# A change to a kernel

A Trainium2 kernel in raw Bass. Each change is traced through the code before it is run; then its result is given, and at the end why.

## The inputs

From the reference program:

~~~python
D_MODEL = 1024
BATCH = 1
SEQ = 256
DEPTH = 1
GRID_W = 64
CTX_LEN = 256
MIX_WIDTH = D_MODEL
POOL_WIDTH = MIX_WIDTH // 2
N_POOL_GROUPS = 4
POOL_GROUP_DIM = POOL_WIDTH // N_POOL_GROUPS
POOL_WINDOWS = (2, 4, 8, 16)
ATTN_WIDTH = MIX_WIDTH - POOL_WIDTH
N_HEADS = 8
HEAD_DIM = ATTN_WIDTH // N_HEADS
NA_KH = 8
NA_KW = 16
NA_QB = 16
NA_KB = 32
NA_NCB = GRID_W // NA_QB
D_FF = 4 * D_MODEL
N_MOD = 6
EPS = 1e-6
CHUNK = 64
A_HEADS = D_MODEL // 128
A_HEAD_DIM = 64
A_LEFT_CHUNKS = 8
A_BAND = A_LEFT_CHUNKS + 1
A_MAX_REL = 128
B_HEADS = D_MODEL // 128
B_Q_LORA = D_MODEL // 4
B_KV_LORA = D_MODEL // 8
B_NOPE = 64
B_ROPE = 32
B_V_DIM = 64
B_QK_DIM = B_NOPE + B_ROPE
ROPE_THETA = 10000.0
Q_BLOCK = 128
A_WIDTH = A_HEADS * A_HEAD_DIM
B_WIDTH = B_HEADS * B_V_DIM
D_MIX = A_WIDTH + B_WIDTH
IN_COLS = 3 * A_WIDTH + B_Q_LORA + B_KV_LORA + B_ROPE
D_FF_2 = ((8 * D_MODEL // 3 + 127) // 128) * 128
NEG_INF = -1e30
_drawn_inputs = setup_inputs
def setup_inputs(seed=0):
    out = dict(first_inputs(seed))
    for name, value in second_inputs(seed + 1).items():
        if name != "x":
            out[name + "_2"] = value
    return out
def setup_inputs(seed=0):
    import zlib
    import numpy as np
    out = dict(_drawn_inputs(seed))
    spreads = {}
    factors = {'rpb': 8.0,
     'ffn1_norm_2': 2.842,
     'mix_norm_2': 4.282,
     'a_q_norm_2': 8.0,
     'a_k_norm_2': 8.0,
     'b_q_lat_norm_2': 8.0,
     'b_kv_lat_norm_2': 6.834,
     'b_q_nope_norm_2': 8.0,
     'b_q_rope_norm_2': 8.0,
     'b_k_nope_norm_2': 8.0,
     'b_k_rope_norm_2': 8.0,
     'ffn2_norm_2': 2.886}
    for name, (base, spread) in spreads.items():
        noise = np.random.default_rng([zlib.crc32(name.encode()), seed]).standard_normal(out[name].shape)
        drawn = base * np.exp(spread * noise) if base else spread * noise
        out[name] = __import__('jax').numpy.asarray(drawn.astype(out[name].dtype))
    for name, factor in factors.items():
        out[name] = (out[name] * factor).astype(out[name].dtype)
    return out
~~~

## The kernel

This version passes the check below. Parts that the changes do not touch are left out, as marked.

~~~python
from contextlib import ExitStack
import numpy as np
import concourse.bass as bass
from concourse import mybir
F32 = mybir.dt.float32
F32R = mybir.dt.float32r
ALU = mybir.AluOpType
ACT = mybir.ActivationFunctionType
AX_X = mybir.AxisListType.X
P = 128
D = 1024
KT = D // P
L = 256
FM = 32
F2 = 22
EPS = 1e-6
# ... lines 17 to 42 left out
def stream_plan():
# ... lines 44 to 63 left out
    def ffn(a):
        for what, f in mlp_order(F2, FFN_LAG):
            if what == "up" and f < 2:
                s.extend((a + "_rows", 2 * f + j, 1024, "H") for j in range(2))
            elif what == "up":
                s.append((a + "_gate", f - 2, 1024, "H"))
                s.append((a + "_up", f - 2, 1024, "H"))
            else:
                s.append((a + "_down", f, 1024, "H"))
# ... lines 73 to 82 stand in the diff
def build(nc, t):
    with ExitStack() as ctx:
        def sb(name, shape, dt=F32):
            return ctx.enter_context(nc.sbuf_tensor(name, shape, dt))
        def sem(name):
            return ctx.enter_context(nc.semaphore(name))
# ... lines 89 to 93 left out
        T = sb("T", [P, 2, KT, 512], F32R)
        Th, Tl = T[:, 0], T[:, 1]
# ... lines 96 to 99 left out
        sc = [sb(f"sc{i}", [P, 512]) for i in range(3)]
        PT = [sb(f"PT{i}", [P, 4, L]) for i in range(2)]
        big_at = nc.sbuf_base
        big = sb("big", [P, 11776])
        st = sb("st", [P, 1152])
        ones = sb("ones", [P, P])
        ps = [ctx.enter_context(nc.psum_tensor(f"ps{i}", [P, 512], F32)) for i in range(8)]
        def col(name, a=0, b=None):
            at, n = COLS[name]
            return cols[:, at + a:at + (n if b is None else b)]
        stat_at = [0]
        def stat(n):
            a = stat_at[0]
            stat_at[0] += n
            assert stat_at[0] <= 1152
            return st[:, a:a + n]
        ident = col("ident")
# ... lines 117 to 123 left out
        NK = 416
# ... lines 125 to 127 left out
        dT = PT[0]
        inv = big[:, 10400:11424].rearrange("p (g w) -> p g w", g=4)
        acc = big[:, 1024:2048]
        flat = [PT[i][:, :, :].rearrange("p a b -> p (a b)") for i in range(2)]
        srcs = [x[:, 0, :], x[:, 1, :], cx[:, 0, :], cx[:, 1, :]]
        dsts = [xn[:, 0, :], xn[:, 1, :], cx[:, 0, :], cx[:, 1, :]]
# ... lines 134 to 140 stand in the diff
            return buf[:, 2 * i:2 * i + 2, :].rearrange("p a b -> p (a b)")
        qTa = big[:, 0:1024].rearrange("p (a b) -> p a b", a=4)
        kTa = big[:, 1024:2048].rearrange("p (a b) -> p a b", a=4)
        Va = big[:, 2048:3072].rearrange("p (a b) -> p a b", a=2)
        qTb = big[:, 3072:5120].rearrange("p (a b) -> p a b", a=8)
        kTb = big[:, 5120:7168].rearrange("p (a b) -> p a b", a=8)
# ... lines 147 to 153 stand in the diff
        sq = [G1[:, 0:512], G1[:, 512:1024]]
        qln = [junk[0][:, 0:384], junk[1][:, 0:384]]
        mask = col("mask").rearrange("p (t w) -> p t w", t=2)
        half, idle = stat(8), stat(1)
# ... lines 158 to 164 stand in the diff
        krn, gq8 = stat(64), stat(1)
        lat_s, lat_v, lat_r = stat(6), stat(6), stat(6)
        qk_s, qk_v, qk_r = ([stat(8) for _ in range(4)] for _ in range(3))
        qh_s, qh_v, qh_r = ([stat(8) for _ in range(4)] for _ in range(3))
        kh_s, kh_v, kh_r = ([stat(4) for _ in range(4)] for _ in range(3))
        plan = stream_plan()
        H = [n for n, c in enumerate(plan) if c[3] == "H"]
# ... lines 172 to 174 left out
        CH = {plan[n][0:2]: h for h, n in enumerate(H)}
# ... lines 176 to 179 left out
        blocks = [(3072 + 2048 * i, 4096 + 2048 * i) for i in range(4)] + [(8192, 9216), (0, 1024), (2048, 10240),
# ... lines 181 to 190 left out
        def lead(h):
            n = h
            while n + 1 < NH and PREV[n + 1] < h:
                n += 1
            return n
# ... lines 196 to 198 left out
        s_cols, s_late, s_x, s_cx, s_inv, s_b1, s_bA, s_g1, s_g2, s_gp, s_out = (
            sem("s_" + n) for n in ("cols", "late", "x", "cx", "inv", "b1", "bA", "g1", "g2", "gp", "out"))
        s_hi, s_lo, s_used, s_msum, s_whole = (sem("s_" + n) for n in ("hi", "lo", "used", "msum", "whole"))
        s_half, s_const, s_silz, s_silu, s_sc1b, s_rowA, s_rowD, s_rowT, s_mod, s_ss1, s_v, s_rs, s_xn = (
            sem("s_" + n) for n in ("half", "const", "silz", "silu", "sc1b", "rowA", "rowD", "rowT", "mod", "ss1", "v",
                                    "rs", "xn"))
        s_xTp, s_xTa, s_Th1, s_T1 = (sem("s_" + n) for n in ("xTp", "xTa", "Th1", "T1"))
        s_uz, s_u, s_q, s_k, s_vv, s_pwz, s_win, s_poolp, s_pTh, s_pTl = (
            sem("s_" + n) for n in ("uz", "u", "q", "k", "vv", "pwz", "win", "poolp", "pTh", "pTl"))
# ... lines 208 to 215 stand in the diff
        s_mra, s_mrd, s_hrP, s_hra, s_hrd, s_ra, s_sum, s_si, s_fd, s_ha, s_hl = (
            sem("s_" + n) for n in ("mra", "mrd", "hrP", "hra", "hrd", "ra", "sum", "si", "fd", "ha", "hl"))
        s_rot, s_gq8, s_latsq, s_latv, s_latr, s_lat, s_lT, s_lTh, s_lTl = (
            sem("s_" + n) for n in ("rot", "gq8", "latsq", "latv", "latr", "lat", "lT", "lTh", "lTl"))
        s_kr, s_qr, s_qksq, s_qks, s_qkv, s_qkr, s_qkn, s_qkT, s_qkTa, s_va = (
            sem("s_" + n) for n in ("kr", "qr", "qksq", "qks", "qkv", "qkr", "qkn", "qkT", "qkTa", "va"))
        s_qhsq, s_qhs, s_qhv, s_qhr, s_qhn, s_khsq, s_khs, s_khv, s_khr, s_khn, s_vb, s_thP, s_thA = (
            sem("s_" + n) for n in ("qhsq", "qhs", "qhv", "qhr", "qhn", "khsq", "khs", "khv", "khr", "khn", "vb", "thP",
                                    "thA"))
# ... lines 225 to 233 stand in the diff
        QB, KB, VB, LB = [4, 5], [6, 7], [4, 5], [6, 7]
        AHEAD_B = [[4, 5], [4, 5], LB, [4, 5]]
# ... lines 236 to 247 stand in the diff
            return 12 + 2 * (b - 2) + i + 1
        def rs_at(b, i, which):
# ... lines 250 to 264 left out
        def xt(k, off, i):
            return (Th[:, k, off + i * P:off + (i + 1) * P], Tl[:, k, off + i * P:off + (i + 1) * P])
# ... lines 267 to 273 left out
        def bias2(h, i, n):
            j = 8 * i + h
            return arena[:, j * L:j * L + n] if h < 8 else mask[:, i, 0:n]
        def pairs(u):
            return u.rearrange("p (j c) -> p j c", c=2)
        def twice(u):
            return u.unsqueeze(2).broadcast_to([P, u.shape[1], 2])
        def wide(u, heads, c0):
            v = u[:, :, c0:c0 + 16]
            return v.broadcast_to([P, 8, 16]) if heads == 1 else v
        block = ctx.enter_context(nc.Block())
        @block.sync
# ... lines 286 to 292 stand in the diff
                if n == CH_AT["w_in_q", 0]:
                    e.dma_start(cx, t["ctx"].rearrange("(i p) d -> p i d", p=P)).then_inc(s_cx, 16)
                    e.dma_start(big[:, 10400:11424], t["invcnt"].partition_broadcast(P)).then_inc(s_inv, 16)
# ... lines 296 to 330 left out
        def _(e):
# ... lines 332 to 346 left out
            def rotate(i, src, cos, sin, heads, dst, s, n0):
                a, b = (u[:, 0:heads, :] for u in rab)
                e.tensor_tensor(a, src, cos[:, i, :].unsqueeze(1).broadcast_to([P, heads, 32]), ALU.mult).then_inc(s, 1)
                e.tensor_tensor(b, src, sin[:, i, :].unsqueeze(1).broadcast_to([P, heads, 32]), ALU.mult).then_inc(s, 1)
                e.wait_ge(s, n0 + 2)
                e.tensor_tensor(dst[:, :, 64:80], wide(a, heads, 0), wide(b, heads, 16), ALU.subtract).then_inc(s, 1)
                e.tensor_tensor(dst[:, :, 80:96], wide(b, heads, 0), wide(a, heads, 16), ALU.add).then_inc(s, 1)
                e.wait_ge(s, n0 + 4)
# ... lines 355 to 357 left out
            e.tensor_tensor(lat_r, lat_v, half[:, 0:6], ALU.pow).then_inc(s_latr, 1)
            e.wait_ge(s_rot, 4)
# ... lines 360 to 374 stand in the diff
            scales(3)
            for i in range(2):
# ... lines 377 to 380 left out
        def _(e):
            split_at = [0]
            def split(upto):
                while split_at[0] <= min(upto, NH - 1):
                    h = split_at[0]
                    n, w = H[h], plan[H[h]][2]
                    e.wait_ge(s_raw[n % RAW], lands(n))
                    if PREV[h] >= 0:
                        e.wait_ge(s_used, PREV[h] + 1)
# ... lines 390 to 396 stand in the diff
                        e.wait_ge(s_pv, 16)
                    e.activation(HI[SLOT[h]][:, 0:w], raw[n % RAW][:, 0:w], ACT.Copy).then_inc(s_hi, 1)
                    split_at[0] += 1
# ... lines 400 to 408 left out
            def load_table(fn):
                e.wait_ge(s_half, 1)
                if tables[0]:
                    e.wait_ge(s_table, tables[0])
                tables[0] += 1
                e.activation(idle, half[:, 0:1], fn).then_inc(s_table, 1)
# ... lines 415 to 487 left out
            def near_attention():
                for n in range(11):
# ... lines 490 to 495 left out
                    if n < 8:
                        for hh in range(2):
# ... lines 498 to 500 left out
                            e.activation(u, u, ACT.Exp, bias=nsm[:, j:j + 1], scale=-1.0,
                                         accum_out=nsr[:, j:j + 1]).then_inc(s_nexp, 1)
                    m = n - 1
                    if 0 <= m < 8:
# ... lines 505 to 509 left out
                        e.activation(PT1[2 * m % 4], ps[2][:, :], ACT.Copy).then_inc(s_npa, 1)
# ... lines 511 to 513 left out
                        split(CH["w_out", n - 3])
# ... lines 515 to 541 stand in the diff
                    e.wait_ge(s_xadd, x_n(b, i, n))
# ... lines 543 to 555 left out
            def turned(b, i, k0, k1):
                gain, banks, here = GAIN[b], TURN_B[b][i], slice(i * P, (i + 1) * P)
                for k in range(k0, k1):
                    src = ps[banks[k % 4]][:, 0:P]
# ... lines 560 to 663 left out
            for i in range(2):
                for n, (c0, c1) in enumerate(((0, 256), (256, 384), (384, 416))):
                    if 3 * i + n >= 2:
                        e.wait_ge(s_latsq, 3 * i + n - 1)
                    e.activation(sq[(3 * i + n) % 2][:, 0:c1 - c0], ps[LB[i]][:, c0:c1], ACT.Square,
                                 accum_out=lat_s[:, 3 * i + n:3 * i + n + 1]).then_inc(s_latsq, 1)
            for j in range(4):
                split(lead(CH["w_in2_q", j]))
            for c, g in ((0, col("g_ql", 0, 1)), (1, col("g_ql", 1, 2)), (2, col("g_kvl"))):
                e.wait_ge(s_lT, c + 1)
                e.activation(Th[:, c, L:], ps[c][:, 0:L], ACT.Copy, scale=g).then_inc(s_lTh, 1)
            def qk_squares(p, banks, h):
# ... lines 676 to 682 stand in the diff
            def qk_turned(p, banks, dst, g):
                for i in range(2):
                    e.wait_ge(s_qkT, 2 * p + i + 1)
                    e.activation(dst[:, :, i * P:(i + 1) * P], ps[banks[i]][:, :].rearrange("p (a q) -> p a q", a=4),
# ... lines 687 to 748 stand in the diff
            swiglu(2, "ffn2")
            split(NH - 1)
            for i in range(2):
                if i == 0:
                    e.wait_ge(s_part, 5)
                else:
                    e.wait_ge(s_used, NH)
# ... lines 756 to 761 left out
        def _(e):
# ... lines 763 to 777 left out
            def split(upto):
                while split_at[0] <= min(upto, NH - 1):
                    h = split_at[0]
                    n, w = H[h], plan[H[h]][2]
                    while sum_at[0] < len(M) and M[sum_at[0]] < n:
                        sum_mod()
                    e.wait_ge(s_hi, h + 1)
                    e.tensor_tensor(LO[SLOT[h]][:, 0:w], raw[n % RAW][:, 0:w], HI[SLOT[h]][:, 0:w],
                                    ALU.subtract).then_inc(s_lo, 1)
                    split_at[0] += 1
# ... lines 788 to 930 left out
            e.scalar_tensor_tensor(out=A2, in0=sc2, scalar=1.0, in1=col("g_mlp"), op0=ALU.add,
                                   op1=ALU.mult).then_inc(s_A2, 1)
# ... lines 933 to 975 stand in the diff
                e.wait_ge(squares, count)
                e.tensor_scalar(bv[:, q:q + 1], bs[:, 2 * q:2 * q + 1], bs[:, 2 * q + 1:2 * q + 2], EPS, ALU.add,
                                ALU.add).then_inc(s_v, 1)
# ... lines 979 to 1129 left out
            def qk_scales(p):
                for i in range(2):
                    m = 2 * p + i
                    e.wait_ge(s_qksq, m + 1)
                    e.tensor_reduce(qk_s[m], sq[i][:, :].rearrange("p (h d) -> p h d", h=8), AX_X,
                                    ALU.add).then_inc(s_qks, 1)
                    e.wait_ge(s_qks, m + 1)
                    e.tensor_scalar(qk_v[m], qk_s[m], 1 / 64, EPS, ALU.mult, ALU.add).then_inc(s_qkv, 1)
            def qk_scaled(p, banks):
                for i in range(2):
                    m = 2 * p + i
                    e.wait_ge(s_qkr, m + 1)
                    if p:
                        e.wait_ge(s_qkT, i + 1)
                    e.tensor_tensor(qn[i].rearrange("p (h d) -> p h d", h=8),
                                    ps[banks[i]][:, :].rearrange("p (h d) -> p h d", h=8),
                                    qk_r[m].unsqueeze(2).broadcast_to([P, 8, 64]), ALU.mult).then_inc(s_qkn, 1)
            def q_sums(i, n):
                m = 2 * i + n
                o = sq[m % 2][:, 0:384].rearrange("p (h d) -> p h d", h=4)
                s, v = qh_s[m], qh_v[m]
                e.wait_ge(s_qhsq, m + 1)
                e.tensor_reduce(s[:, 0:4], o[:, :, 0:64], AX_X, ALU.add).then_inc(s_qhs, 1)
                e.tensor_reduce(s[:, 4:8], o[:, :, 64:96], AX_X, ALU.add).then_inc(s_qhs, 1)
                e.wait_ge(s_qhs, 2 * m + 2)
                e.tensor_scalar(v[:, 0:4], s[:, 0:4], 1 / 64, EPS, ALU.mult, ALU.add).then_inc(s_qhv, 1)
                e.tensor_scalar(v[:, 4:8], s[:, 4:8], 1 / 32, EPS, ALU.mult, ALU.add).then_inc(s_qhv, 1)
            def q_scaled(i, n):
                m = 2 * i + n
                r, src = qh_r[m], ps[FB[i][n]][:, 0:384].rearrange("p (h d) -> p h d", h=4)
# ... lines 1160 to 1209 stand in the diff
            h = boundary(3)
            swiglu(2, "ffn2")
# ... lines 1212 to 1229 left out
        def _(e):
# ... lines 1231 to 1373 left out
            def near_attention():
                e.wait_ge(s_mcol, 1)
                for n in range(10):
# ... lines 1377 to 1407 left out
                    if 0 <= m < 8:
# ... lines 1409 to 1416 left out
                        for c, v in ((0, 2), (1, 3), (2, i), (3, 1 - i)):
                            r = slice(e0, e0 + 32) if c == 3 else slice(0, P)
                            for hh in range(2):
                                hd = 2 * hp + hh
                                mm = e.matmul(ps[6][64 * hh:64 * hh + 64, m % 4 * P:m % 4 * P + P],
# ... lines 1422 to 1434 left out
                for k in (2, 3):
                    out_first("w_out", k)
# ... lines 1437 to 1481 stand in the diff
                tstat(CH[name, k], ACCB, lhs, 512, k == 0, k == 7).then_inc(s_used, 1)
            def out_first(name, k):
                return tstat(CH[name, k], [ACCB[0]], [[xt(k, L, 0)]], 512, k == 0, k == 7)
            def out_second(name, k):
                tstat(CH[name, k], [ACCB[1]], [[xt(k, L, 1)]], 512, k == 0, k == 7).then_inc(s_used, 1)
# ... lines 1487 to 1602 left out
            def by_row(name, banks, js):
                for j in js:
                    lhs = [[xt(2 * j + i, 0, 0), xt(2 * j + i, 0, 1)] for i in range(2)]
                    tstat(CH[name, j], [[b] for b in banks], lhs, 512, j == 0, j == 3).then_inc(s_used, 1)
            def qk_turned(p, banks):
                for i in range(2):
                    e.wait_ge(s_qkn, 2 * p + i + 1)
                    for a in range(4):
                        m = e.transpose(ps[banks[i]][:, a * P:(a + 1) * P], qn[i][:, a * P:(a + 1) * P], ident)
                    m.then_inc(s_qkT, 1)
            by_row("w_in2_q", QB, range(4))
            e.wait_ge(s_lat, 6)
            for c in range(3):
# ... lines 1616 to 1671 stand in the diff
            second(0)
# ... lines 1673 to 1777 left out
~~~

## The check

Each version is built for the chip and then run in the instruction-level simulator with its race detector on. The run must end, and the outputs must be finite and agree with the reference within bounds. A version can fail by a data race, a semaphore race, a deadlock, NaN or inf, wrong values, a read of memory that it has not written, or a refusal by the build. The simulator fills memory that was never written with NaN and refuses most reads of bytes that still belong to an earlier tile. The race detector takes semaphore waits and drains, with what follows from them, as order. Queue order serves between TensorE's matmuls and transposes, except in the row-tile case below; on another engine it does not order a compute instruction's write after an earlier compute instruction's read, whatever the distance. It also counts as data races, when nothing orders them, two engines on one PSUM bank and 32-partition quadrant, reads included; two matmuls from different row tiles of one tiling mode into one bank and quadrant; and two Pool instructions in which different Q7 cores both read or both write the same 16 partitions, the cores being counted from each operand's start partition. A wait on an engine's compute instruction covers its earlier compute instructions. Most reads of SBUF or PSUM bytes last written under another tensor's name are refused, padding included.

## Change 1, to the kernel above

~~~diff
--- before.py
+++ after.py
@@ -73,10 +73,8 @@
     ffn("ffn1")
     s.extend(("w_in2_l", j, 832, "H") for j in range(4))
     s.extend(("w_in2_q", j, 1024, "H") for j in range(4))
-    s.extend(("w_in2_k", j, 1024, "H") for j in range(4))
-    s.extend(("w_uq", j, 768, "H") for j in range(2))
-    s.extend(("w_in2_v", j, 1024, "H") for j in range(4))
-    s.append(("w_ukv", 0, 1024, "H"))
+    k, v = ([("w_in2_" + name, j, 1024, "H") for j in range(4)] for name in "kv")
+    s += k[0:1] + [("w_uq", j, 768, "H") for j in range(2)] + k[1:] + v[0:2] + [("w_ukv", 0, 1024, "H")] + v[2:]
     s.extend(("w_out2", k, 1024, "H") for k in range(8))
     ffn("ffn2")
     return s
@@ -134,7 +132,6 @@
         junk = [PT[1][:, 2 * i:2 * i + 2, :].rearrange("p a b -> p (a b)") for i in range(2)]
         bufs1 = [s[:, 0:NK] for s in sc] + [big[:, 8960 + NK * n:8960 + NK * (n + 1)] for n in range(3)]
         PT1 = [flat[n // 2][:, n % 2 * 512:n % 2 * 512 + 512] for n in range(4)]
-        bufs2 = [sc[n % 3][:, L * (n // 3):L * (n // 3 + 1)] for n in range(6)]
         fbuf = [PT[0][:, i, :] for i in range(4)]
         rbuf = [PT[1][:, i, :] for i in range(4)]
         def rows_of(buf, i):
@@ -147,7 +144,7 @@
         Vb = big[:, 7168:8192].rearrange("p (a b) -> p a b", a=2)
         qf = big[:, 8192:9728].rearrange("p (t h d) -> p t h d", t=2, h=8)
         kf = big[:, 9728:11264].rearrange("p (t h d) -> p t h d", t=2, h=8)
-        ropet = big[:, 11264:11520].rearrange("p (t h d) -> p t h d", t=1, h=8)[:, 0]
+        ropet = [u.rearrange("p (h d) -> p h d", h=8) for u in (big[:, 11264:11520], sc[2][:, 0:256])]
         cq, sq_t, ck, sk = (big[:, 11520 + 64 * i:11520 + 64 * (i + 1)].rearrange("p (t d) -> p t d", t=2)
                             for i in range(4))
         qn = [G2[:, 0:512], G2[:, 512:1024]]
@@ -158,7 +155,7 @@
         ss1, v1, r1 = stat(8), stat(4), stat(4)
         modc, A1, sc1b = stat(16), stat(16), stat(8)
         sh2, sc2, A2 = stat(8), stat(8), stat(8)
-        sm, sr, sri = ([stat(1) for _ in range(32)] for _ in range(3))
+        sm, sr, sri = (stat(32) for _ in range(3))
         nsm, nsr, nsi = stat(16), stat(16), stat(16)
         bs, bv, br = stat(32), stat(16), stat(16)
         rab = [stat(256).rearrange("p (h d) -> p h d", h=8), stat(256).rearrange("p (h d) -> p h d", h=8)]
@@ -208,8 +205,8 @@
         s_mrow, s_G, s_mcol, s_A2 = (sem("s_" + n) for n in ("mrow", "G", "mcol", "A2"))
         s_nsc, s_nadd, s_nexp, s_nrcp, s_nnrm, s_ntr, s_npa, s_npd, s_npv, s_noh, s_nol = (
             sem("s_" + n) for n in ("nsc", "nadd", "nexp", "nrcp", "nnrm", "ntr", "npa", "npd", "npv", "noh", "nol"))
-        s_sc, s_add, s_exp, s_rcp, s_nrm, s_tr, s_pta, s_ptd, s_pv, s_hdh, s_hdl = (
-            sem("s_" + n) for n in ("sc", "add", "exp", "rcp", "nrm", "tr", "pta", "ptd", "pv", "hdh", "hdl"))
+        s_sc0, s_sc, s_add, s_exp, s_rcp, s_nrm, s_tr, s_pt, s_pv, s_hdh, s_hdl = (
+            sem("s_" + n) for n in ("sc0", "sc", "add", "exp", "rcp", "nrm", "tr", "pt", "pv", "hdh", "hdl"))
         s_part, s_sqp, s_gm, s_xadd, s_sqx, s_xnd, s_xna, s_tp, s_tTh, s_tfa, s_tfd, s_tTl, s_ahead = (
             sem("s_" + n) for n in ("part", "sqp", "gm", "xadd", "sqx", "xnd", "xna", "tp", "tTh", "tfa", "tfd",
                                     "tTl", "ahead"))
@@ -225,9 +222,8 @@
         s_fm, s_fa, s_fv = (sem("s_" + n) for n in ("fm", "fa", "fv"))
         s_table = sem("s_table")
         WIN = [3, 7, 12, 18]
-        ATT = dict(n=32, tiles=(128, 256), heads=16, bufs=bufs2)
-        LAG = 4
-        SB = [4, 5]
+        STEPS = 16
+        SB, TURN, OUT = [6, 7], 4, 5
         ROT = [4, 5, 6, 7]
         FB = [[0, 1], [2, 3]]
         ACCB = [[0, 1], [2, 3]]
@@ -236,12 +232,10 @@
         TURN_B = [[[0, 1, 6, 7], [0, 1, 2, 3]], [[0, 1, 6, 7], [0, 1, 2, 3]], [[0, 1, 4, 5], [0, 1, 2, 3]],
                   [[0, 1, 6, 7], [0, 1, 2, 3]]]
         N_AHEAD = [512, 512, 416, 512]
-        def by_dve(m):
-            return m % 3 == 2
-        def pta_n(m):
-            return (m + 1) - (m + 1) // 3
-        def ptd_n(m):
-            return (m + 1) // 3
+        OUT_SPLIT = [6, 7, 8, 9, 10, 11, 12, 13]
+        def step(n):
+            pair, i = divmod(n, 2)
+            return pair, i, i + 1, sc[n % 3][:, 0:2 * P * (i + 1)].rearrange("p (h k) -> p h k", h=2)
         def rs_n(b, i, which):
             if b < 2:
                 return 4 + 4 * b + 2 * i + which + 1
@@ -286,7 +280,7 @@
         def _(e):
             row = t["rows"]
             e.dma_start(cols[:, 0:EARLY], t["cols"][:, 0:EARLY]).then_inc(s_cols, 16)
-            n_g1, n_gp3, n_bA = H[16], H[CH["ffn1_gate", 0]] + 8, H[CH["w_uq", 0]]
+            n_g1, n_gp3, n_bA = H[16], H[CH["ffn1_gate", 0]] + 8, H[CH["w_in2_k", 2]]
             for n, (name, j, w, kind) in enumerate(plan):
                 if n == 0:
                     e.dma_start(x[:, :, :], t["x"].rearrange("(i p) d -> p i d", p=P)).then_inc(s_x, 16)
@@ -360,15 +354,21 @@
             for i in range(2):
                 e.wait_ge(s_lat, 3 * i + 3)
                 rotate(i, krn[:, 32 * i:32 * i + 32].unsqueeze(1), ck, sk, 1, kf[:, i], s_kr, 4 * i)
-            for m in range(4):
+            def qk_roots(m):
                 e.wait_ge(s_qkv, m + 1)
                 e.tensor_tensor(qk_r[m], qk_v[m], half[:, 0:8], ALU.pow).then_inc(s_qkr, 1)
+            def q_rotated(i):
+                e.wait_ge(s_qhn, 4 * i + 4)
+                rotate(i, ropet[i], cq, sq_t, 8, qf[:, i], s_qr, 4 * i)
+            qk_roots(0)
+            qk_roots(1)
             for m in range(4):
                 e.wait_ge(s_qhv, 2 * m + 2)
                 e.tensor_tensor(qh_r[m], qh_v[m], half[:, 0:8], ALU.pow).then_inc(s_qhr, 1)
-            for i in range(2):
-                e.wait_ge(s_qhn, 4 * i + 4)
-                rotate(i, ropet, cq, sq_t, 8, qf[:, i], s_qr, 4 * i)
+            q_rotated(0)
+            qk_roots(2)
+            qk_roots(3)
+            q_rotated(1)
             for m in range(4):
                 e.wait_ge(s_khv, m + 1)
                 e.tensor_tensor(kh_r[m], kh_v[m], half[:, 0:4], ALU.pow).then_inc(s_khr, 1)
@@ -390,7 +390,7 @@
                     if h == EXT2:
                         e.wait_ge(s_thP, 8)
                     if h == EXT2 + 1:
-                        e.wait_ge(s_sc, 16)
+                        e.wait_ge(s_sc, 8)
                     if h == EXT2 + 2:
                         e.wait_ge(s_pv, 8)
                     if h == EXT2 + 3:
@@ -515,27 +515,24 @@
             near_attention()
             split(CH["w_out", 7])
             def attention(fill):
-                A = ATT
-                nb = len(A["bufs"])
-                for n in range(A["n"] + LAG + 1):
-                    m = n - LAG
-                    if 0 <= m < A["n"] and not by_dve(m):
-                        hd, i = divmod(m, 2)
-                        nt = A["tiles"][i] // P
+                for n in range(STEPS + 3):
+                    m = n - 2
+                    if 0 <= m < STEPS:
+                        w = 2 * P * step(m)[2]
                         e.wait_ge(s_tr, m + 1)
-                        if hd >= 2:
-                            e.wait_ge(s_pv, hd - 1)
-                        e.activation(PT[hd % 2][:, 0:nt, i * P:(i + 1) * P],
-                                     ps[6][:, 0:nt * P].rearrange("p (c q) -> p c q", c=nt), ACT.Copy).then_inc(s_pta, 1)
-                    m = n - LAG - 1
-                    if m >= 0 and m % 4 == 3:
-                        hd = m // 2
-                        e.wait_ge(s_pv, hd + 1)
-                        e.activation(Th[:, hd // 2, L:], ps[7][:, 0:L], ACT.Copy).then_inc(s_hdh, 1)
-                    if n < A["n"]:
-                        u = A["bufs"][n % nb][:, 0:A["tiles"][n % 2]]
-                        e.wait_ge(s_add, n + 1)
-                        e.activation(u, u, ACT.Exp, bias=sm[n], scale=-1.0, accum_out=sr[n]).then_inc(s_exp, 1)
+                        if m >= 4:
+                            e.wait_ge(s_pv, m - 3)
+                        e.activation(PT1[m % 4][:, 0:w], ps[TURN][:, 0:w], ACT.Copy).then_inc(s_pt, 1)
+                    if n >= 4 and n % 2 == 0:
+                        pair = n // 2 - 2
+                        e.wait_ge(s_pv, n - 2)
+                        e.activation(Th[:, pair, L:], ps[OUT][:, pair % 2 * L:(pair % 2 + 1) * L], ACT.Copy).then_inc(s_hdh, 1)
+                    if n < STEPS:
+                        for hh in range(2):
+                            j, u = 2 * n + hh, step(n)[3][:, hh, :]
+                            e.wait_ge(s_add, j + 1)
+                            e.activation(u, u, ACT.Exp, bias=sm[:, j:j + 1], scale=-1.0,
+                                         accum_out=sr[:, j:j + 1]).then_inc(s_exp, 1)
                     fill(n)
             def scale_squares(b, i):
                 for n in range(2):
@@ -676,7 +673,7 @@
                 e.wait_ge(s_used, h + 1)
                 for i in range(2):
                     if p:
-                        e.wait_ge(s_qks, i + 1)
+                        e.wait_ge(s_qhs, 8)
                     else:
                         e.wait_ge(s_latsq, 6)
                     e.activation(sq[i][:, :], ps[banks[i]][:, :], ACT.Square).then_inc(s_qksq, 1)
@@ -687,62 +684,64 @@
                                  ACT.Copy, scale=g).then_inc(s_qkTa, 1)
             def q_squares(i, n):
                 m = 2 * i + n
-                e.wait_ge(s_qks, 4)
+                e.wait_ge(s_used, CH["w_uq", 1] + 1)
+                e.wait_ge(s_qks, 2)
                 if m >= 2:
                     e.wait_ge(s_qhs, 2 * (m - 2) + 2)
                 e.activation(sq[m % 2][:, 0:384], ps[FB[i][n]][:, 0:384], ACT.Square).then_inc(s_qhsq, 1)
-            qk_squares(0, QB, CH["w_in2_q", 3])
-            for j in range(4):
-                split(lead(CH["w_in2_k", j]))
-            load_table(ACT.Exp)
-            e.wait_ge(s_gq8, 1)
-            qk_turned(0, QB, qTa, gq8)
-            qk_squares(1, KB, CH["w_in2_k", 3])
-            split(lead(CH["w_uq", 1]))
-            split(lead(CH["w_in2_v", 0]))
-            e.wait_ge(s_used, CH["w_uq", 1] + 1)
-            q_squares(0, 0)
-            q_squares(0, 1)
-            split(lead(CH["w_in2_v", 1]))
-            qk_turned(1, KB, kTa, col("g_ak"))
-            q_squares(1, 0)
-            q_squares(1, 1)
-            split(lead(CH["w_in2_v", 3]))
-            e.wait_ge(s_used, CH["w_in2_v", 3] + 1)
-            for i in range(2):
-                e.activation(Va[:, i, :], ps[VB[i]][:, :], ACT.Copy).then_inc(s_va, 1)
-            split(lead(CH["w_in2_v", 3] + 1))
+            def k_squares(m):
+                i, c = divmod(m, 2)
+                src = ps[FB[i][c]][:, :].rearrange("p (h d) -> p h d", h=4)
+                e.wait_ge(s_used, CH["w_ukv", 0] + 1)
+                if m >= 2:
+                    e.wait_ge(s_khs, m - 1)
+                else:
+                    e.wait_ge(s_qks, 4)
+                e.activation(sq[m % 2][:, 0:256].rearrange("p (h d) -> p h d", h=4), src[:, :, 0:64],
+                             ACT.Square).then_inc(s_khsq, 1)
+                e.activation(Vb[:, i, c * 256:(c + 1) * 256].rearrange("p (h d) -> p h d", h=4), src[:, :, 64:128],
+                             ACT.Copy).then_inc(s_vb, 1)
             def heads_turned(dst, g, n0, m):
                 i, n = divmod(m, 2)
                 e.wait_ge(s_thP, n0 + m + 1)
                 e.activation(dst[0:96, 4 * n:4 * n + 4, i * P:(i + 1) * P],
                              ps[FB[i][n]][0:96, :].rearrange("p (h q) -> p h q", h=4), ACT.Copy,
                              scale=cols[0:96, COLS[g][0]:COLS[g][0] + 1]).then_inc(s_thA, 1)
+            qk_squares(0, QB, CH["w_in2_q", 3])
+            split(lead(CH["w_in2_k", 0]))
+            split(lead(CH["w_uq", 0]))
+            load_table(ACT.Exp)
+            split(lead(CH["w_uq", 1]))
+            for m in range(4):
+                q_squares(*divmod(m, 2))
+            split(lead(CH["w_in2_k", 1]))
+            split(lead(CH["w_in2_k", 2]))
+            e.wait_ge(s_gq8, 1)
+            qk_turned(0, QB, qTa, gq8)
+            split(lead(CH["w_in2_k", 3]))
+            qk_squares(1, KB, CH["w_in2_k", 3])
+            split(lead(CH["w_in2_v", 0]))
+            split(lead(CH["w_in2_v", 1]))
+            k_squares(0)
+            k_squares(1)
+            qk_turned(1, KB, kTa, col("g_ak"))
+            k_squares(2)
+            k_squares(3)
             def fill2(n):
-                for m, at in enumerate((2, 3, 5, 6)):
-                    if n == at:
-                        heads_turned(qTb, "g_bq", 0, m)
-                if n == 7:
-                    split(lead(CH["w_ukv", 0]))
-                for m in range(4):
-                    i, c = divmod(m, 2)
-                    if n == 9 + m:
-                        src = ps[FB[i][c]][:, :].rearrange("p (h d) -> p h d", h=4)
-                        e.wait_ge(s_used, CH["w_ukv", 0] + 1)
-                        if m >= 2:
-                            e.wait_ge(s_khs, m - 1)
-                        else:
-                            e.wait_ge(s_qhs, 2 * (m + 2) + 2)
-                        e.activation(sq[m % 2][:, 0:256].rearrange("p (h d) -> p h d", h=4), src[:, :, 0:64],
-                                     ACT.Square).then_inc(s_khsq, 1)
-                        e.activation(Vb[:, i, c * 256:(c + 1) * 256].rearrange("p (h d) -> p h d", h=4),
-                                     src[:, :, 64:128], ACT.Copy).then_inc(s_vb, 1)
-                    if n == 11 + m:
-                        heads_turned(kTb, "g_bk", 4, m)
-                for at, k in ((17, 4), (19, 5), (21, 6), (25, 7)):
+                if n == 1:
+                    e.wait_ge(s_used, CH["w_in2_v", 3] + 1)
+                    for i in range(2):
+                        e.activation(Va[:, i, :], ps[VB[i]][:, :], ACT.Copy).then_inc(s_va, 1)
+                if 2 <= n < 4:
+                    heads_turned(kTb, "g_bk", 0, 2 * n - 4)
+                    heads_turned(kTb, "g_bk", 0, 2 * n - 3)
+                if 4 <= n < 6:
+                    heads_turned(qTb, "g_bq", 4, 2 * n - 8)
+                    heads_turned(qTb, "g_bq", 4, 2 * n - 7)
+                for k, at in enumerate(OUT_SPLIT):
                     if n == at:
                         split(CH["w_out2", k])
-                if n == 32:
+                if n == STEPS:
                     load_table(ACT.Silu)
             attention(fill2)
             h = boundary(3)
@@ -933,43 +932,35 @@
             mod_row_full(0, G1, s_g1, 16)
             split(CH["w_out", 7])
             def attention(fill):
-                A = ATT
-                nb = len(A["bufs"])
-                for n in range(A["n"] + LAG + 1):
-                    m = n - LAG
-                    if 0 <= m < A["n"] and by_dve(m):
-                        hd, i = divmod(m, 2)
-                        nt = A["tiles"][i] // P
-                        e.wait_ge(s_tr, m + 1)
-                        if hd >= 2:
-                            e.wait_ge(s_pv, hd - 1)
-                        e.tensor_copy(PT[hd % 2][:, 0:nt, i * P:(i + 1) * P],
-                                      ps[6][:, 0:nt * P].rearrange("p (c q) -> p c q", c=nt)).then_inc(s_ptd, 1)
-                    m = n - LAG - 1
-                    if m >= 0 and m % 4 == 3:
-                        k = m // 4
-                        e.wait_ge(s_hdh, k + 1)
-                        e.tensor_tensor(Tl[:, k, L:], ps[7][:, 0:L], Th[:, k, L:], ALU.subtract).then_inc(s_hdl, 1)
-                    if n < A["n"]:
-                        hd, i = divmod(n, 2)
-                        w = A["tiles"][i]
-                        u = A["bufs"][n % nb][:, 0:w]
-                        scale = 1.0 if hd < 8 else float(96 ** -0.5)
+                for n in range(STEPS + 3):
+                    if n < STEPS:
+                        pair, i, blocks, u = step(n)
+                        w = P * blocks
+                        scale = 1.0 if pair < 4 else float(96 ** -0.5)
                         e.wait_ge(s_sc, n + 1)
-                        if n >= nb:
-                            e.wait_ge(s_tr, n - nb + 1)
+                        if n >= 3:
+                            e.wait_ge(s_tr, n - 2)
                         if n == 0:
                             e.wait_ge(s_bA, 16)
-                        e.tensor_tensor_reduce(out=u, in0=ps[SB[n % 2]][:, 0:w], in1=bias2(hd, i, w), scale=-scale,
-                                               scalar=3e38, op0=ALU.add, op1=ALU.min,
-                                               accum_out=sm[n]).then_inc(s_add, 1)
+                        if n == 2:
+                            e.wait_ge(s_qr, 8)
+                        for hh in range(2):
+                            j = 2 * n + hh
+                            e.tensor_tensor_reduce(out=u[:, hh, :], in0=ps[SB[n % 2]][:, hh * w:(hh + 1) * w],
+                                                   in1=bias2(2 * pair + hh, i, w), scale=-scale, scalar=3e38, op0=ALU.add,
+                                                   op1=ALU.min, accum_out=sm[:, j:j + 1]).then_inc(s_add, 1)
                     m = n - 1
-                    if 0 <= m < A["n"]:
-                        u = A["bufs"][m % nb][:, 0:A["tiles"][m % 2]]
-                        e.wait_ge(s_exp, m + 1)
-                        e.reciprocal(sri[m], sr[m]).then_inc(s_rcp, 1)
+                    if 0 <= m < STEPS:
+                        u, r = step(m)[3], sri[:, 2 * m:2 * m + 2]
+                        e.wait_ge(s_exp, 2 * m + 2)
+                        e.reciprocal(r, sr[:, 2 * m:2 * m + 2]).then_inc(s_rcp, 1)
                         e.wait_ge(s_rcp, m + 1)
-                        e.tensor_scalar(u, u, sri[m], None, ALU.mult).then_inc(s_nrm, 1)
+                        e.tensor_tensor(u, u, r.unsqueeze(2).broadcast_to([P, 2, u.shape[2]]), ALU.mult).then_inc(s_nrm, 1)
+                    if n >= 4 and n % 2 == 0:
+                        pair = n // 2 - 2
+                        e.wait_ge(s_hdh, pair + 1)
+                        e.tensor_tensor(Tl[:, pair, L:], ps[OUT][:, pair % 2 * L:(pair % 2 + 1) * L], Th[:, pair, L:],
+                                        ALU.subtract).then_inc(s_hdl, 1)
                     fill(n)
             def sum_of_squares(b, i, which, squares, count):
                 q = rs_at(b, i, which)
@@ -1160,50 +1151,48 @@
                 e.wait_ge(s_qhr, m + 1)
                 e.tensor_tensor(qf[:, i, 4 * n:4 * n + 4, 0:64], src[:, :, 0:64],
                                 r[:, 0:4].unsqueeze(2).broadcast_to([P, 4, 64]), ALU.mult).then_inc(s_qhn, 1)
-                if i:
-                    e.wait_ge(s_qr, 4)
-                e.tensor_tensor(ropet[:, 4 * n:4 * n + 4, :], src[:, :, 64:96],
+                e.tensor_tensor(ropet[i][:, 4 * n:4 * n + 4, :], src[:, :, 64:96],
                                 r[:, 4:8].unsqueeze(2).broadcast_to([P, 4, 32]), ALU.mult).then_inc(s_qhn, 1)
+            def k_sums(m):
+                e.wait_ge(s_khsq, m + 1)
+                e.tensor_reduce(kh_s[m], sq[m % 2][:, 0:256].rearrange("p (h d) -> p h d", h=4), AX_X,
+                                ALU.add).then_inc(s_khs, 1)
+                e.wait_ge(s_khs, m + 1)
+                e.tensor_scalar(kh_v[m], kh_s[m], 1 / 64, EPS, ALU.mult, ALU.add).then_inc(s_khv, 1)
+            def k_scaled(m):
+                i, c = divmod(m, 2)
+                e.wait_ge(s_khr, m + 1)
+                e.wait_ge(s_vb, m + 1)
+                e.tensor_tensor(kf[:, i, 4 * c:4 * c + 4, 0:64],
+                                ps[FB[i][c]][:, :].rearrange("p (h d) -> p h d", h=4)[:, :, 0:64],
+                                kh_r[m].unsqueeze(2).broadcast_to([P, 4, 64]), ALU.mult).then_inc(s_khn, 1)
             qk_scales(0)
-            for j in range(2):
-                split(lead(CH["w_in2_k", j]))
+            split(lead(CH["w_in2_k", 0]))
+            split(lead(CH["w_uq", 0]))
             qk_scaled(0, QB)
-            for j in range(2, 4):
-                split(lead(CH["w_in2_k", j]))
-            qk_scales(1)
             split(lead(CH["w_uq", 1]))
-            split(lead(CH["w_in2_v", 0]))
-            qk_scaled(1, KB)
-            q_sums(0, 0)
-            q_sums(0, 1)
-            split(lead(CH["w_in2_v", 1]))
-            q_sums(1, 0)
-            q_sums(1, 1)
-            split(lead(CH["w_in2_v", 2]))
+            for m in range(4):
+                q_sums(*divmod(m, 2))
+            split(lead(CH["w_in2_k", 1]))
             q_scaled(0, 0)
             q_scaled(0, 1)
-            split(lead(CH["w_in2_v", 3]))
-            split(lead(CH["w_in2_v", 3] + 1))
+            split(lead(CH["w_in2_k", 2]))
+            q_scaled(1, 0)
+            q_scaled(1, 1)
+            split(lead(CH["w_in2_k", 3]))
+            qk_scales(1)
+            split(lead(CH["w_in2_v", 0]))
+            split(lead(CH["w_in2_v", 1]))
+            qk_scaled(1, KB)
+            k_sums(0)
+            k_sums(1)
+            k_sums(2)
+            k_sums(3)
             def fill2(n):
-                if n < 2:
-                    q_scaled(1, n)
-                if n == 7:
-                    split(lead(CH["w_ukv", 0]))
-                for m in range(4):
-                    i, c = divmod(m, 2)
-                    if n == 9 + m:
-                        e.wait_ge(s_khsq, m + 1)
-                        e.tensor_reduce(kh_s[m], sq[m % 2][:, 0:256].rearrange("p (h d) -> p h d", h=4), AX_X,
-                                        ALU.add).then_inc(s_khs, 1)
-                        e.wait_ge(s_khs, m + 1)
-                        e.tensor_scalar(kh_v[m], kh_s[m], 1 / 64, EPS, ALU.mult, ALU.add).then_inc(s_khv, 1)
-                    if n == 10 + m:
-                        e.wait_ge(s_khr, m + 1)
-                        e.wait_ge(s_vb, m + 1)
-                        e.tensor_tensor(kf[:, i, 4 * c:4 * c + 4, 0:64],
-                                        ps[FB[i][c]][:, :].rearrange("p (h d) -> p h d", h=4)[:, :, 0:64],
-                                        kh_r[m].unsqueeze(2).broadcast_to([P, 4, 64]), ALU.mult).then_inc(s_khn, 1)
-                for at, k in ((17, 4), (19, 5), (21, 6), (25, 7)):
+                if 1 <= n < 3:
+                    k_scaled(2 * n - 2)
+                    k_scaled(2 * n - 1)
+                for k, at in enumerate(OUT_SPLIT):
                     if n == at:
                         split(CH["w_out2", k])
             attention(fill2)
@@ -1437,45 +1426,59 @@
                 for k in (4, 5, 6):
                     e.wait_ge(s_nol, 2 * k - 7)
                     out_first("w_out", k)
-            def attention(score, v_of, fill):
-                A = ATT
-                nn = A["n"]
-                for n in range(nn + LAG + 1):
-                    m = n - LAG
-                    if 0 <= m < nn:
-                        u, nt = A["bufs"][m % len(A["bufs"])], A["tiles"][m % 2] // P
+            def attention(fill):
+                def score(n, hh):
+                    pair, i, blocks, _ = step(n)
+                    w = P * blocks
+                    o = ps[SB[n % 2]][:, hh * w:(hh + 1) * w]
+                    if pair < 4:
+                        r = slice(64 * hh, 64 * hh + 64)
+                        return e.matmul(o, qTa[r, pair, i * P:(i + 1) * P], kTa[r, pair, 0:w], start=True, stop=True)
+                    hd = 2 * pair + hh - 8
+                    return e.matmul(o, qTb[0:96, hd, i * P:(i + 1) * P], kTb[0:96, hd, 0:w], start=True, stop=True)
+                for n in range(STEPS + 3):
+                    if n == 0:
+                        e.wait_ge(s_qkTa, 4)
+                    if n == 8:
+                        e.wait_ge(s_thA, 8)
+                    if n < STEPS:
+                        if n >= 2:
+                            e.wait_ge(s_add, 2 * n - 2)
+                        score(n, 0).then_inc(s_sc0, 1)
+                    if n < 2:
+                        by_row("w_in2_v", VB, [2 + n])
+                    m = n - 2
+                    if 0 <= m < STEPS:
+                        _, _, blocks, u = step(m)
                         e.wait_ge(s_nrm, m + 1)
-                        if m == 0:
-                            e.wait_ge(s_qkTa, 4)
-                        elif by_dve(m - 1):
-                            e.wait_ge(s_ptd, ptd_n(m - 1))
+                        if m:
+                            e.wait_ge(s_pt, m)
                         else:
-                            e.wait_ge(s_pta, pta_n(m - 1))
-                        for c in range(nt):
-                            i = e.transpose(ps[6][:, c * P:(c + 1) * P], u[:, c * P:(c + 1) * P], ident)
-                        i.then_inc(s_tr, 1)
-                    m = n - LAG - 1
-                    if m >= 0 and m % 2 == 1:
-                        hd = m // 2
-                        r0, nk = 64 * (hd % 2), A["tiles"][1] // P
-                        e.wait_ge(s_pta, pta_n(m))
-                        e.wait_ge(s_ptd, ptd_n(m)) if ptd_n(m) else None
-                        if hd == 0:
                             e.wait_ge(s_va, 2)
-                        if hd == 8:
+                        for c in range(blocks):
+                            for hh in range(2):
+                                mm = e.transpose(ps[TURN][:, (2 * c + hh) * P:(2 * c + hh + 1) * P],
+                                                 u[:, hh, c * P:(c + 1) * P], ident)
+                        mm.then_inc(s_tr, 1)
+                    if n < STEPS:
+                        e.wait_ge(s_sc0, n + 1)
+                        score(n, 1).then_inc(s_sc, 1)
+                    m = n - 3
+                    if 0 <= m < STEPS:
+                        pair, _, blocks, _ = step(m)
+                        e.wait_ge(s_pt, m + 1)
+                        if m == 8:
                             e.wait_ge(s_vb, 4)
-                        if hd % 2 == 0 and hd:
-                            e.wait_ge(s_hdl, hd // 2)
-                        for c in range(nk):
-                            q0 = 0 if c * P < A["tiles"][0] else P
-                            i = e.matmul(ps[7][r0:r0 + 64, q0:L], v_of(hd, c), PT[hd % 2][:, c, q0:L], start=(c == 0),
-                                         stop=(c == nk - 1), skip_group_check=True)
-                        i.then_inc(s_pv, 1)
-                    if n < nn:
-                        hd, i = divmod(n, 2)
-                        if n >= 2:
-                            e.wait_ge(s_add, n - 1)
-                        score(hd, i, ps[SB[n % 2]][:, 0:A["tiles"][i]]).then_inc(s_sc, 1)
+                        if m >= 2 and m % 2 == 0:
+                            e.wait_ge(s_hdl, m // 2)
+                        for c in range(blocks):
+                            for hh in range(2):
+                                hd = (2 * pair + hh) % 8
+                                mm = e.matmul(ps[OUT][64 * hh:64 * hh + 64, m % 4 * P:(m % 4 + 1) * P],
+                                              (Va if pair < 4 else Vb)[:, c, 64 * hd:64 * hd + 64],
+                                              PT1[m % 4][:, (2 * c + hh) * P:(2 * c + hh + 1) * P], start=(c == 0),
+                                              stop=(c == blocks - 1))
+                        mm.then_inc(s_pv, 1)
                     fill(n)
             def out_whole(name, k):
                 lhs = [[xt(k, L, 0), xt(k, L, 1)]]
@@ -1616,56 +1619,44 @@
                 for i in range(2):
                     m = e.transpose(ps[c][:, i * P:(i + 1) * P], qln[i][:, c * P:(c + 1) * P], ident)
                 m.then_inc(s_lT, 1)
-            by_row("w_in2_k", KB, range(4))
-            qk_turned(0, QB)
+            by_row("w_in2_k", KB, range(1))
             e.wait_ge(s_lTl, 3)
             for k in range(2):
                 tstat(CH["w_uq", k], FB, [[xt(k, L, 0), xt(k, L, 1)]], 384, k == 0, k == 1).then_inc(s_used, 1)
+            by_row("w_in2_k", KB, range(1, 3))
+            qk_turned(0, QB)
+            by_row("w_in2_k", KB, range(3, 4))
             e.wait_ge(s_qkTa, 2)
             by_row("w_in2_v", VB, range(2))
+            e.wait_ge(s_qhn, 8)
+            tstat(CH["w_ukv", 0], FB, [[xt(2, L, 0), xt(2, L, 1)]], 512, True, True).then_inc(s_used, 1)
             qk_turned(1, KB)
-            by_row("w_in2_v", VB, range(2, 4))
-            def score2(hd, i, o):
-                w = ATT["tiles"][i]
-                if hd == 0:
-                    e.wait_ge(s_qkTa, 4)
-                    e.wait_ge(s_va, 2)
-                if hd == 8:
-                    e.wait_ge(s_thA, 8)
-                if hd < 8:
-                    r0 = 64 * (hd % 2)
-                    return e.matmul(o, qTa[r0:r0 + 64, hd // 2, i * P:(i + 1) * P], kTa[r0:r0 + 64, hd // 2, 0:w],
-                                    start=True, stop=True)
-                return e.matmul(o, qTb[0:96, hd - 8, i * P:(i + 1) * P], kTb[0:96, hd - 8, 0:w], start=True, stop=True)
-            def heads_turned(src, i, n):
+            def heads_turned(src, m):
+                i, n = divmod(m, 2)
                 for hd in range(4):
-                    m = e.transpose(ps[FB[i][n]][0:96, hd * P:(hd + 1) * P], src[:, i, 4 * n + hd, :], ident)
-                m.then_inc(s_thP, 1)
+                    mm = e.transpose(ps[FB[i][n]][0:96, hd * P:(hd + 1) * P], src[:, i, 4 * n + hd, :], ident)
+                mm.then_inc(s_thP, 1)
             def fill2(n):
-                for m, at in enumerate((2, 3, 5, 6)):
-                    if n == at:
-                        e.wait_ge(s_qhn, 4 * (m // 2) + 4)
-                        e.wait_ge(s_qr, 4 * (m // 2) + 4)
-                        heads_turned(qf, *divmod(m, 2))
-                if n == 7:
-                    e.wait_ge(s_thA, 4)
-                    tstat(CH["w_ukv", 0], FB, [[xt(2, L, 0), xt(2, L, 1)]], 512, True, True).then_inc(s_used, 1)
-                for m in range(4):
-                    if n == 11 + m:
-                        e.wait_ge(s_khn, 2 * (m // 2) + 2)
-                        e.wait_ge(s_kr, 4 * (m // 2) + 4)
-                        e.wait_ge(s_vb, m + 1)
-                        heads_turned(kf, *divmod(m, 2))
-                for at, k in ((17, 0), (19, 1)):
+                if 2 <= n < 4:
+                    for m in (2 * n - 4, 2 * n - 3):
+                        e.wait_ge(s_khn, m + 1)
+                        e.wait_ge(s_kr, 8)
+                        heads_turned(kf, m)
+                if 4 <= n < 6:
+                    for m in (2 * n - 8, 2 * n - 7):
+                        e.wait_ge(s_qr, 8)
+                        e.wait_ge(s_thA, m + 1)
+                        heads_turned(qf, m)
+                for at, k in ((8, 0), (9, 1)):
                     if n == at:
                         e.wait_ge(s_thA, 8)
                         e.wait_ge(s_hdl, k + 1)
                         out_whole("w_out2", k)
-                for at, k in ((21, 2), (25, 3), (28, 4), (29, 5), (33, 6)):
+                for at, k in ((10, 2), (11, 3), (13, 4), (15, 5), (17, 6)):
                     if n == at:
                         e.wait_ge(s_hdl, k + 1)
                         out_first("w_out2", k)
-            attention(score2, lambda hd, c: (Va if hd < 8 else Vb)[:, c, (hd % 8) * 64:(hd % 8 + 1) * 64], fill2)
+            attention(fill2)
             boundary(3, first_out("w_out2", s_hdl, 8), second_out("w_out2", s_hdl, 8))
             first, second = swiglu(2, "ffn2")
             first().then_inc(s_part, 1)
~~~

### Trace

1. Hunks in order.
- Plan becomes k0, uq0, uq1, k1, k2, k3, v0, v1, ukv, v2, v3, `w_out2`.
- `bufs2` goes; `ropet` becomes two buffers, the second `sc[2][:, 0:256]`.
- `sm, sr, sri` become 32-column stats; `s_sc0`, `s_pt` replace `s_pta`, `s_ptd`.
- `SB, TURN, OUT = [6, 7], 4, 5`; 16 steps of two heads in `sc[n % 3]`.
- `n_bA` moves to k2.
- Pool roots and rotations are reordered; `EXT2 + 1` waits for `s_sc` 8.
- ScalarE, VectorE and TensorE attention loops, preludes and `fill2` are rewritten, using `PT1`.

2. Sizes and legality. The stats stay 3×32 columns, and one semaphore is added for one removed. At i=1, w=256: a score bank holds 2×256=512 floats, as do `sc` and each `PT1` slot. Each new VectorE instruction has at most one PSUM input; Pool touches none. uq0 was fifth in the old sequence and k2 is fifth in the new one, so the bias load keeps its place.

3. Are ukv, v2 and v3 split in time? The last split before the loop is `split(lead(CH["w_in2_v", 1]))`, the next is at n=6, and TensorE needs v3 = v1+3 at n=1. `lead` advances while `PREV[n + 1] < h`, so a ring of S slots gives h+S−1, which reaches v3 for S≥4. The lines defining `PREV` are left out. That split waits only on chunks up to v0, which TensorE issues after `s_qkTa` 2, raised earlier on ScalarE.

4. Extension slots. `s_sc` 8 now means steps 0–7, all of `qTa`/`kTa`. `s_pv` counts steps: 8 ends the `Va` reads, 16 ends all. `s_thP` 8 still covers both `kf` and `qf`. The meanings survive the recount.

5. `sq` reuse. `q_squares` waits `s_qks` 2, then `s_qhs` 2 and 4 for m=2, 3. `qk_squares(1)` waits `s_qhs` 8. `k_squares` waits `s_qks` 4 for m<2, then `s_khs` 1 and 2. Every overwrite follows the reduce that read the old content.

6. Banks 0–3. uq writes after `s_lTl` 3. `q_scaled` m follows ScalarE's read through `s_qhsq`→`s_qhv`→`s_qhr`. ukv writes after `s_qhn` 8. `k_scaled` waits `s_vb` m+1, ScalarE's last read of that bank. The `kf` transposes wait `s_khn` m+1 and `s_kr` 8; ScalarE reads at `s_thP` 1–4. The `qf` transposes wait `s_thA` m+1 and `s_qr` 8; ScalarE reads at 5–8. `out_whole` waits `s_thA` 8.

7. Can the prelude lock? Pool: roots 0, 1, four `qh` roots, `q_rotated(0)` (`s_qhn` 4), roots 2, 3 (`s_qkv` 3, 4), `q_rotated(1)`, `kh` roots. VectorE: `q_scaled` ×4, `qk_scales(1)`, `qk_scaled(1)` (`s_qkr` 3, 4), `k_sums`. Each Pool wait is fed by a VectorE instruction ahead of the one needing the result. ScalarE's `k_squares(2)` needs `k_sums(0)`, which needs only `s_khsq` 1. No cycle forms.

8. `ropet[1]`. VectorE writes `sc[2][:, 0:256]` under the name `sc2` in `q_scaled(1, n)`; Pool reads after `s_qhn` 8. Step 2 overwrites it, and `if n == 2: e.wait_ge(s_qr, 8)` stands before that write. The removed `s_qr` 4 wait guarded the shared buffer, which no longer exists. Earlier users of `sc[2]` are partly in omitted lines.

9. Score banks. n=0 writes bank 6 after `s_qkTa` 4, ScalarE's last read of banks 6, 7. For pair<4, hh=0 uses rows 0–63 and hh=1 rows 64–127 of the array, into one bank. The Trainium skill, PSUM — Partial Sum Buffer, says different row tiles must not use one bank together. `e.wait_ge(s_sc0, n + 1)` separates them. n=2 waits `s_add` 2, n=8 waits 14, n=15 waits 28: both reads of step n−2, which themselves followed `s_sc`. n=8 also waits `s_thA` 8.

10. Softmax buffers. n=3 reuses `sc[0]` after `s_tr` 1; n=15 after `s_tr` 13, the transposes of step 12. Exp j waits `s_add` j+1; the reciprocal waits `s_exp` 2m+2; the multiply waits `s_rcp` m+1; transposes wait `s_nrm` m+1. The two reduces of a step write disjoint halves and disjoint `sm` columns.

11. Bank 4 and `PT1`. m=0 waits `s_va` 2, after ScalarE copied banks 4 and 5; later m wait `s_pt` m. ScalarE writes `PT1[m % 4]` after `s_pv` m−3: m=4 after step 0, m=15 after step 11. It copies w=256·blocks columns, exactly the blocks 2c+hh written. `qln` in `PT[1]` was read by TensorE transposes that precede `s_tr` 1.

12. Bank 5. Step m writes columns m%4·128, equal to pair%2·256+i·128. ScalarE reads pair 0 at n=4 after `s_pv` 2, pair 7 at n=18 after 16; VectorE follows `s_hdh`. m=2 waits `s_hdl` 1, m=14 waits 7, and odd m queue behind those waits. The two heads' groups interleave, hh=0 in quadrants 0–1 and hh=1 in 2–3. The same skill page states that a first matmul clears bits only for the quadrants it writes, and never data, so the finished step m−1 stays readable. `skip_group_check=True` is gone; how the group check treats interleaved groups is not in the printed lines, and the Trainium skill does not say.

13. Values. `bias2(2 * pair + hh, i, w)` keeps the head index; the scale switches at pair 4, head 8; `hd = (2 * pair + hh) % 8` picks the V columns; rows 64·hh match the old `r0`. `Th[:, pair, L:]` is overwritten after `s_pv`, which covers ukv's read of `xt(2, L, ·)`.

14. Loop progress. TensorE n=1 issues v3; ScalarE fill 1 raises `s_va`; TensorE n=2 transposes, then needs `s_khn` 2 from VectorE fill 1. Fill 3 needs `s_khn` 4 from VectorE fill 2, which needs `s_sc` 3 and `s_exp` 4, both earlier. n=5 needs `s_hdl` 1: VectorE n=4, fed by ScalarE n=4, fed by `s_pv` 2 from TensorE n=4. Fill 11 needs `s_hdl` 4 (VectorE n=10), fill 17 needs 7 (n=16); chunk k is split at 6+k, before its use. `range(19)` delivers `s_hdl` 8, which covers the last reads of banks 4–7 before `boundary(3)`. The Silu load at n=16 follows the last Exp at n=15.

15. Weighing. No printed line yields a race, a cycle or a wrong index. The open points are the ring depth behind `lead` and the dropped group flag, both outside the printed code. The riskiest new access is the pair of row-tiled scores in one bank, closed by `e.wait_ge(s_sc0, n + 1)`; next is the `sc[2]` alias, closed by the `s_qr` 8 wait. The version is expected to pass.

Verdict before the run: it passes the check (chance of passing: 77 in 100).

### Result

The version passed the check. It also gave the right result on a Trainium2 chip.

## Why change 1 passed

A near version failed with a data race:

~~~text
PsumBankConflict: PSUM bank conflict (core 0): PE WRITE(ps6) and the earlier PE WRITE(ps6) both use PSUM bank 6, partitions 0-31, and nothing orders them: the earlier instruction is PE instruction #2975 and engine PE is only synchronized with PE instructions through #2974. PSUM collision: two Tensor Engine matmuls from different row tiles (stationary operands at SBUF partitions 0 and 64, tiling mode 64x128) write the same PSUM bank quadrant (partitions 0-127 and 0-127) without ordering. The PE array runs different row tiles of one tiling mode concurrently; on trn2 this is NRT error 1004 (PSUM_COLLISION) at 4 or more fp32 columns per matmul and silently wrong sums at 1-2 columns.
[cut]
~~~

From that version to this one:

~~~diff
--- before.py
+++ after.py
@@ -206,6 +206,6 @@
         s_nsc, s_nadd, s_nexp, s_nrcp, s_nnrm, s_ntr, s_npa, s_npd, s_npv, s_noh, s_nol = (
             sem("s_" + n) for n in ("nsc", "nadd", "nexp", "nrcp", "nnrm", "ntr", "npa", "npd", "npv", "noh", "nol"))
-        s_sc, s_add, s_exp, s_rcp, s_nrm, s_tr, s_pt, s_pv, s_hdh, s_hdl = (
-            sem("s_" + n) for n in ("sc", "add", "exp", "rcp", "nrm", "tr", "pt", "pv", "hdh", "hdl"))
+        s_sc0, s_sc, s_add, s_exp, s_rcp, s_nrm, s_tr, s_pt, s_pv, s_hdh, s_hdl = (
+            sem("s_" + n) for n in ("sc0", "sc", "add", "exp", "rcp", "nrm", "tr", "pt", "pv", "hdh", "hdl"))
         s_part, s_sqp, s_gm, s_xadd, s_sqx, s_xnd, s_xna, s_tp, s_tTh, s_tfa, s_tfd, s_tTl, s_ahead = (
             sem("s_" + n) for n in ("part", "sqp", "gm", "xadd", "sqx", "xnd", "xna", "tp", "tTh", "tfa", "tfd",
@@ -1445,5 +1445,5 @@
                         if n >= 2:
                             e.wait_ge(s_add, 2 * n - 2)
-                        score(n, 0)
+                        score(n, 0).then_inc(s_sc0, 1)
                     if n < 2:
                         by_row("w_in2_v", VB, [2 + n])
@@ -1462,4 +1462,5 @@
                         mm.then_inc(s_tr, 1)
                     if n < STEPS:
+                        e.wait_ge(s_sc0, n + 1)
                         score(n, 1).then_inc(s_sc, 1)
                     m = n - 3
~~~

The fragile place is TensorE's `score`. Both heads of a step write one bank, `ps[SB[n % 2]][:, hh * w:(hh + 1) * w]`, on all 128 partitions. For `pair < 4` the operands are sliced by `slice(64 * hh, 64 * hh + 64)`, so hh=0 starts at SBUF partition 0 and hh=1 at 64: two row tiles.

The rule comes from the Trainium skill, PSUM — Partial Sum Buffer: different row tiles of one tiling mode may not use one bank and quadrant at once, and software must order them. The message states the same. `score(n, 0).then_inc(s_sc0, 1)` with `e.wait_ge(s_sc0, n + 1)` holds the second matmul until the first completes. The old code wrote one score per step and rewrote a bank only behind `e.wait_ge(s_add, n - 1)`.

The near version lacks that increment and wait. Its message names two writes to `ps6`, the earlier being PE instruction #2975 while PE is synchronized only through #2974, with stationary operands at partitions 0 and 64, tiling 64x128. The pair is likely `score(0, 0)` and `score(0, 1)`, since `SB[0]` is 6. The `w_in2_v` matmuls queued between them gave no order that the detector counts. At 128 columns per matmul, above the threshold of 4, the message gives error 1004 for such an overlap on a chip; no chip run of the near version is shown.

The trace in hindsight. Step 9 decided it: it found the two row tiles in one bank and closed them with `e.wait_ge(s_sc0, n + 1)`, the wait the near version lacks.

Step 3 rested on the omitted `PREV` lines and an assumed ring of S slots. Step 4 rested on the omitted extension-slot layout, step 8 on omitted earlier users of `sc[2]`, step 12 on unknown behaviour of the group check without `skip_group_check=True`, and step 14 on the omitted `boundary`. The pass settles these for this version: v2, v3 and ukv are split in time, and the simulator accepts the interleaved groups in bank 5. The check's comparison with the reference and the chip run both confirm the output values.

To carry over. When a change packs two matmuls into one PSUM bank on the same partitions, compare the start partitions of their stationary operands. If they are different row tiles of one tiling mode, look for a wait or an explicit drain that puts the second after the first has completed, such as a semaphore incremented by the first matmul and awaited before the second, because queue order and disjoint columns do not separate them.
